# A change to a kernel

A Trainium2 kernel in Tile for eight cores. Each change is traced through the code before it is run; then its result is given, and at the end why.

## The inputs

From the reference program:

~~~python
D_MODEL = 1024
BATCH = 1
SEQ = 2048
DEPTH = 1
GRID_W = 64
CTX_LEN = 256
N_HEADS = 8
HEAD_DIM = 64
D_ATTN = N_HEADS * HEAD_DIM
D_HYENA = 512
HYENA_ORDER = 2
FILTER_HIDDEN = 64
POS_BANDS = 16
POS_FEATS = 1 + 2 * POS_BANDS
DECAY_TARGET = 1e-2
DECAY_FAST_PCT = 0.3
DECAY_SLOW_PCT = 1.5
D_FF = 2816
CONV_WIDTH = 3
WIN_ROWS = 8
WIN_COLS = 16
ROPE_BASE = 10000.0
RMS_EPS = 1e-6
N_BRANCHES = 2
N_MOD = 6
D_IN = 3 * D_ATTN + (HYENA_ORDER + 1) * D_HYENA + N_BRANCHES * D_MODEL
kernel_name = 'hybrid_na_hyena_convffn_dit_block'
~~~

## The kernel

This version passes the check below. Parts that the changes do not touch are left out, as marked.

~~~python
import math
import ml_dtypes
import numpy as np
import concourse.bass as bass
from concourse import mybir
from concourse.libnrt import PhysicalAddress, get_dma_mask_from_physical, logical_to_physical_core_id
BF = mybir.dt.bfloat16
F32 = mybir.dt.float32
AF = mybir.ActivationFunctionType
ALU = mybir.AluOpType
AX = mybir.AxisListType
NPBF = ml_dtypes.bfloat16
# ... lines 13 to 15 left out
T = 256
W = 290
# ... lines 18 to 27 left out
def _consts():
# ... lines 29 to 32 left out
    sq, pq, sk, pk = (np.zeros((128, 128)) for _ in range(4))
    for i in range(64):
        sq[i, i] = 1.0
# ... lines 36 to 88 left out
    fwd = np.stack([np.cos(th), -np.sin(th)], axis=2).astype(NPBF)
# ... lines 90 to 98 left out
    rope = np.stack([np.cos(ang), np.sin(ang)], axis=1)
    rope = np.concatenate([rope, rope], axis=0).astype(NPBF)
# ... lines 101 to 120 left out
    pair = np.zeros((128, 128), np.float32)
    for i in range(128):
        pair[i, i % 64] = 1.0
        pair[i, 64 + i % 64] = 1.0
# ... lines 125 to 132 stand in the diff
    items = sorted([(s, 0, n, x) for n, (s, x) in enumerate(zip(chain, _CHAIN))] + [(s, 1, n, ("gates", n)) for n, s in enumerate(gates)])
    plan = {}
# ... lines 135 to 142 stand in the diff
    C = _consts()
    dram = {k: nc.inline_tensor(v, name="cst_" + k) for k, v in C.items()}
    L = dict(_CONST_LAYOUT)
    out = outs[0]
    cst = tc.alloc_tile_pool(name="cst", bufs=1)
    w8p = tc.alloc_tile_pool(name="w8", bufs=4)
    act = tc.alloc_tile_pool(name="act", bufs=1)
    ps = tc.alloc_tile_pool(name="ps", bufs=1, space=bass.MemoryType.PSUM)
    drp = tc.alloc_tile_pool(name="drp", bufs=1, space=bass.MemoryType.DRAM)
    def mm_ps(name, dtype=F32, shape=None):
        return ps.tile(shape or [128, 512], dtype, name=name, tag="mm", bufs=4)
    def big_ps(name):
        return ps.tile([128, 1024], F32, name=name, tag="big", bufs=2)
# ... lines 156 to 158 left out
    V, S, G, PE = nc.vector, nc.scalar, nc.gpsimd, nc.tensor
# ... lines 160 to 166 left out
    rA, rB, rC = rAt[:], rBt[0:64], rCt[:]
# ... lines 168 to 182 left out
    def a2a(dst, src):
        exchange(dst, src, rearrange="R p S f -> S p R f")
    wt = act.tile([128, 512], BF, name="wt", tag="t1", bufs=4)
    V.memset(wt[:], 0.0)
    def warm(n, t=None):
        t = wt if t is None else t
        p = mm_ps("warm")
        for _ in range(n):
            PE.matmul(p[:], t[:, 0:128], t[:, 0:512], start=True, stop=True)
    RA_ = cst.tile([16, 128], BF, name="RA_", tag="ra")
    RB_ = cst.tile([120, 128], BF, name="RB_")
    def K(name, p0=0, p1=128):
        a, b = L[name]
        return cbt[p0:p1, a:b]
# ... lines 197 to 204 left out
    nc.scalar.dma_start(out=cbt[:, 0:256], in_=dram["cb"][:, 0:256])
    nc.scalar.dma_start(out=xh[1:33, :], in_=ins["ctx"][0])
    colf = cst.tile([128, 4], F32, name="colf")
    nc.scalar.dma_start(out=colf[:], in_=dram["colf"][:])
# ... lines 209 to 211 left out
    wma = act.tile([128, 8, 256], BF, name="wma", tag="FA")
# ... lines 213 to 217 left out
    def load_w(nm, o, parts=1, tag="w8"):
        t = w8p.tile([128, 8, 512], BF, name="w" + nm, tag=tag, bufs=2 if tag == "wx" else None)
        n = 512 // parts
        for h in range(parts):
            nc.sync.dma_start(out=t[:, :, n * h : n * h + n], in_=wi[:, :, 512 * o + n * h : 512 * o + n * h + n])
        wp[nm] = t
# ... lines 224 to 229 stand in the diff
    nc.sync.dma_start(out=RB_[72:120], in_=rows(ins["b_mod"][0, :]))
    for i, nm in enumerate(("norm_mix_pre", "norm_mix_post", "norm_ffn_pre", "norm_ffn_post")):
        nc.sync.dma_start(out=RB_[40 + 8 * i : 48 + 8 * i], in_=rows(ins[nm][0, :]))
    nc.sync.dma_start(out=RB_[0:40], in_=rows(ins["b_in"][0]))
    ident = K("ident")
    ones = K("ones")
    epsc = colf[:, 3:4]
    w1s = cst.tile([67, 128], BF, name="w1s")
    w2s = cst.tile([128, 128], BF, name="w2s")
    w3s = cst.tile([128, 128], BF, name="w3s")
    w3a, w3x = (act.tile([128, 128], BF, name=n, tag="t1", bufs=4) for n in ("w3a", "w3x"))
    sfb = cst.tile([128, 2, 2, 64], BF, name="sfb")
    RC_ = cst.tile([16, 128], BF, name="RC_")
    RD_ = cst.tile([8, 128], BF, name="RD_")
    rp = cst.tile([15, 128], BF, name="rp", tag="rp")
    for t in (w1s, w2s, w3s, w3a, w3x, RC_, RD_, rp):
# ... lines 246 to 248 left out
    for l in range(2):
        nc.gpsimd.dma_start(out=sfb[:, l], in_=two(ins["hy_sin_freq"][0, l : l + 1, :]).broadcast_to([128, 2, 64]))
    for d in range(2):
        c0 = 64 * d
        nc.gpsimd.dma_start(out=w1s[33 * d : 33 * d + 33, c0 : c0 + 64], in_=ins["hy_filt_w1"][0])
    nc.gpsimd.dma_start(out=halves(w1s[66:67, :]), in_=two(ins["hy_filt_b1"][0:1, :]).broadcast_to([1, 2, 64]))
# ... lines 255 to 258 left out
    for d in range(2):
        c0 = 64 * d
# ... lines 261 to 268 left out
    bful = act.tile([128, 15, 64], BF, name="bful")
    bint = act.tile([128, 13, 64], BF, name="bint")
    bed = {i: act.tile([128, 12, 64], BF, name=f"bed{i}") for i in (0, 1, 14, 15)}
# ... lines 272 to 277 left out
    pt = mm_ps("pt", BF, [128, 1024])
# ... lines 279 to 305 left out
    pm = mm_ps("pm")
# ... lines 307 to 312 left out
    warm(1)
    for k in range(8):
        PE.matmul(pss[:, 0:W], ones, sqx[:, k, :], start=(k == 0), stop=(k == 7))
# ... lines 316 to 318 left out
    kr_ = act.tile([128, 2048], BF, name="krt", tag="a1")
    V.memset(kr_[0:64, :], 0.0)
    V.memset(rXt[64:128], 0.0)
    rst = act.tile([128, W], F32, name="rst")
    rsb = act.tile([128, W + 1], BF, name="rsb")
    S.activation(rst[:], pss[:, 0:W], AF.Ln, scale=1.0 / D, bias=epsc)
    S.activation(rsb[:, 1:291], rst[:], AF.Exp, scale=-0.5)
    V.tensor_copy(rsb[:, 0:1], rsb[:, 290:291])
    modA = act.tile([128, 16, 2], F32, name="modA")
    modB = act.tile([128, 32], F32, name="modB")
# ... lines 329 to 335 stand in the diff
    nc.gpsimd.dma_start(out=toe[:], in_=_rd(rpd, 0, [[1, 64], [128, 15], [1, 64]]))
    edge = cst.tile([128, 2], F32, name="edge")
# ... lines 338 to 347 stand in the diff
    nc.sync.dma_start(out=vbias[:], in_=ins["b_in"][0:1, 1024:1536].broadcast_to([128, 512]))
    R2 = cst.tile([128, 128], BF, name="R2", tag="rp")
    R3 = cst.tile([48, 128], BF, name="R3", tag="ra")
    fcw = ins["ffn_conv_w"][0].rearrange("t (a b) -> (t a) b", b=128)
    nc.sync.dma_start(out=R2[:], in_=fcw[0:128])
    nc.sync.dma_start(out=R3[0:4], in_=fcw[128:132])
    nc.sync.dma_start(out=R3[4:48], in_=ins["ffn_conv_b"][0].rearrange("(a b) -> a b", b=128))
# ... lines 355 to 361 stand in the diff
    gates_n = [0]
    def after(ap):
        t = drp.tile(list(ap.shape), BF, name=f"after{gates_n[0]}")
        gates_n[0] += 1
        nc.sync.dma_start(out=t[:], in_=ap)
# ... lines 367 to 372 left out
    def mlp_post(layer, n, p):
        sl = slice(n * 512, n * 512 + 512)
        rn = act.tile([128, 512], F32, name="rn", tag="rr", bufs=2)
        if layer == 0:
            V.tensor_scalar(rn[:], p, MAGIC, None, ALU.add)
        else:
            V.tensor_scalar(rn[:], p, b2c[:, 0:1], MAGIC, ALU.add, ALU.add)
        V.scalar_tensor_tensor(rn[:], rn[:], MAGIC, p, ALU.subtract, ALU.subtract)
# ... lines 381 to 389 stand in the diff
        return pl1[n // 2][:, 512 * (n % 2) : 512 * (n % 2) + 512]
    def l1_mm(n):
# ... lines 392 to 418 stand in the diff
    V.tensor_scalar(qb[:], cols[:, 0:4], 0.125, None, ALU.mult)
    dbg("hT", hT)
    sA = act.tile([128, 8, T], BF, name="sA", tag="sA")
    sB = act.tile([64, 8, T], BF, name="sB", tag="sB")
    sC = act.tile([128, 8, T], BF, name="sC", tag="sC")
    sV = act.tile([128, 8, 2, 64], BF, name="sV", tag="xh")
    sX = act.tile([64, 8, 32], BF, name="sX")
    sU = act.tile([32, 8, 64], BF, name="sU")
    def proj(nm, bc, buf, p0, c1, m):
        p = mm_ps("pj")
        for k in range(8):
            PE.matmul(p[:, 1:c1], wp[nm][:, k, m * 128 : m * 128 + 128], hT[:, k, 1:c1], start=(k == 0), stop=(k == 7))
        proj_post(nm, bc, buf, p0, m, p)
    def proj_post(nm, bc, buf, p0, m, p):
        for h in range(2):
            s = 2 * m + h
            pin = slice(64 * h, 64 * h + 64)
            bias = (qb if nm == "q" else cols)[pin, bc + m : bc + m + 1]
            sc = 0.125 if nm == "q" else 1.0
            pairs = [(buf[p0 : p0 + 64, s, :], p[pin, 1:257])]
            if nm == "k":
                pairs.append((sX[:, s, :], p[pin, 258:W]))
            for o_, i_ in pairs:
                if m % 2 == 0:
                    S.activation(o_, i_, AF.Identity, bias=bias, scale=sc)
                elif nm == "q":
                    V.tensor_scalar(o_, i_, sc, bias, ALU.mult, ALU.add)
                else:
                    V.tensor_scalar(o_, i_, bias, None, ALU.add)
    pvb = big_ps("pvb")
    vps = [pvb[:, 0:512], mm_ps("pj"), pvb[:, 512:1024], mm_ps("pj")]
    for k in range(8):
        for m in range(4):
            PE.matmul(vps[m][:, 1:257], wp["vh"][:, k, m * 128 : m * 128 + 128], hT[:, k, 1:257], start=(k == 0), stop=(k == 7))
# ... lines 453 to 458 stand in the diff
        p = mm_ps("pf")
# ... lines 460 to 466 stand in the diff
            V.tensor_copy(colC[:], pt[:, 0:16])
            V.scalar_tensor_tensor(b2c[:, 0:1], colC[:, 11:12], 1.0 / (2 * math.pi), colC[:, 12:13], ALU.mult, ALU.mult)
            V.tensor_scalar(b2c[:, 1:2], b2c[:, 0:1], SIN2PI, None, ALU.mult)
# ... lines 470 to 475 stand in the diff
    def filt_ex(n):
        exs[n] = ex = act.tile([128, 512], F32, name="ex", tag="rr", bufs=2)
        S.activation(ex[:], iot[:], AF.Exp, scale=dec[:, 1:2], bias=dec[:, 2 + n : 3 + n])
    V.tensor_copy(w3x[64:128, 0:64], w3a[64:128, 0:64])
    V.tensor_copy(w3x[64:128, 64:128], w3s[64:128, 64:128])
    def filt_mm(n):
        sl, ex = slice(n * 512, n * 512 + 512), exs[n]
        p = big_ps("pf3")
        if n < 2:
            PE.matmul(p[:, 0:512], w3s[:], h2[:, sl], start=True, stop=True)
# ... lines 486 to 490 left out
        V.scalar_tensor_tensor(kk[:, sl], p[:, 0:512], colC[:, 8:9], ex[:], ALU.add, ALU.mult)
        if n == 0:
            V.memset(kk[64:128, 0:1], 0.0)
    def filt_abs(n):
# ... lines 495 to 517 stand in the diff
                V.scalar_tensor_tensor(dec[:, 2 + n : 3 + n], dec[:, 1:2], 512.0 * n, dec[:, 2:3], ALU.mult, ALU.add)
            filt_ex(0)
        elif m == 2:
            filt_mm(0)
# ... lines 522 to 526 left out
    kd = drp.tile([2, 64, 2048], BF, name="kd")
    kr = act.tile([128, 16, 128], BF, name="kr", tag="a4")
    def bias_full(a, b):
        p = big_ps("pbz")
        n = (b - a) * 64
        PE.matmul(p[:, 0:n], K("flip", 0, 64), toe[:, a:b, :], start=True, stop=True)
        V.tensor_tensor(
            bful[:, a:b, :],
            p[:, 0:n].rearrange("p (j c) -> p j c", c=64),
# ... lines 536 to 546 stand in the diff
            filt_ex(2)
            filt_abs(1)
        elif m == 1:
            filt_mm(2)
# ... lines 551 to 553 left out
            filt_abs(2)
            bias_full(0, 8)
        else:
            filt_abs(3)
# ... lines 558 to 583 stand in the diff
        V.reciprocal(ksum[:, 1:2], pks[:, 0:1])
        V.tensor_scalar(kb[:], kk[:], ksum[:, 1:2], None, ALU.mult)
# ... lines 586 to 604 stand in the diff
            )
        else:
            for k in range(8):
                for g in range(4):
                    PE.matmul(p[32 * g : 32 * g + 32, 0:128], hT[:, k, c0 : c0 + n], wp["v"][:, k, 128 * g : 128 * g + 128], start=(k == 0), stop=(k == 7))
            for g in range(4):
                V.tensor_tensor(
                    sU[:, 2 * g : 2 * g + 2, :], p[32 * g : 32 * g + 32, 0:128].rearrange("p (s c) -> p s c", s=2),
# ... lines 613 to 621 stand in the diff
        nc.sync.dma_start(out=vx[:, h, :], in_=_rd(rU, 64 * r0, [[64, 4], [512, 32], [1, 64]]))
# ... lines 623 to 676 stand in the diff
    load_w("g2", 8)
    load_w("g3", 9)
    dbg("zz", zz)
    def stage2(src, mats, k0, n, name):
        p = mm_ps(name)
        pv = p[:].rearrange("p (k s c) -> p k s c", k=4, s=2)
        for k in range(n):
            PE.matmul(pv[:, k], mats[:, k0 + k, 0, :], src[:, 1:3, k0 + k, :], start=True, stop=False)
            PE.matmul(pv[:, k], mats[:, k0 + k, 1, :], src[:, 0:2, k0 + k, :], start=False, stop=True)
        return pv
    HA = act.tile([128, 3, 17, 64], BF, name="HA", tag="FA")
    Hs = act.tile([128, 17, 2, 64], BF, name="Hs")
    def s1(g):
        p = mm_ps("pk1")
        for e in range(2):
            PE.matmul(p[:, 204 * e : 204 * e + 204], kr[:, g + e, :], K("s1k"), start=True, stop=True)
        dst_ = HA[:].rearrange("p a b c -> p (a b) c")[:, :, g * 4 : g * 4 + 8].rearrange("p m (e c) -> p e m c", e=2)
        src_ = p[:, 0:408].rearrange("p (e a c) -> p e a c", e=2, c=4)
        if g % 4 == 0:
            S.activation(dst_, src_, AF.Copy)
        else:
            V.tensor_copy(dst_, src_)
    def s2(k0):
        n = min(4, 17 - k0)
        pv = stage2(HA, fwd, k0, n, "pk2")
        if k0 % 8 == 0:
            S.activation(Hs[:, k0 : k0 + n], pv[:, 0:n], AF.Copy)
        else:
            V.tensor_copy(Hs[:, k0 : k0 + n], pv[:, 0:n])
    todo = {}
    def fill(slot):
        for name, *args in FILL.get(slot, ()):
            todo[name](*args)
    gt = act.tile([128, 16, 258], BF, name="gt", tag="f8a")
    def gates(j):
        p = mm_ps("pg")
# ... lines 713 to 719 stand in the diff
    nc.sync.dma_start(out=g2[:], in_=kr_[64:128, 0:8])
    for h in range(2):
        t = w8p.tile([128, 4, D], BF, name="wov", tag="wx", bufs=2)
        for i, nm in enumerate(("w_o_na", "w_o_hy")):
            nc.sync.dma_start(out=t[64 * i : 64 * i + 64], in_=ins[nm][0].rearrange("(r p) n -> p r n", p=64)[:, 4 * h : 4 * h + 4, :])
        wov.append(t)
    wout = []
    for h in range(2):
        t = w8p.tile([128, 8, 512], BF, name="wout", tag="w8")
        nc.sync.dma_start(out=t[:], in_=w8v(ins["w_out"][0])[:, :, 512 * h : 512 * h + 512])
        wout.append(t)
    def mod_b():
        pm = mm_ps("pmb")
        for i in range(4):
            for k in range(8):
                PE.matmul(pm[:, i : i + 1], wmb[:, k, i * 128 : i * 128 + 128], ct[:, 0:1, k], start=(k == 0), stop=(k == 7))
# ... lines 736 to 741 left out
    V.tensor_copy(vm[64:128], vx[0:64, 0:1, :].broadcast_to([64, 12, 64]))
    YS = act.tile([128, 8, 258], BF, name="YS", tag="sq")
    V.memset(YS[:, 0, 0:1], 0.0)
    V.memset(YS[:, 7, 257:258], 0.0)
    st_ = {}
    def geom(i):
# ... lines 748 to 753 stand in the diff
        bt = (bint if inter else bed[i])[:].rearrange("p a b -> p (a b)")
        sp = big_ps("sp")
        q = slice(i * 128, i * 128 + 128)
        PE.matmul(sp[:, 0:512], flat["A"][:, q], kr_[:, k0 : k0 + 512], start=True, stop=True)
        if inter:
            PE.matmul(sp[:, 512:576], flat["A"][:, q], kr_[:, k0 + 512 : k0 + 576], start=True, stop=True)
        PE.matmul(sp[:, nn:tot], flat["A"][:, q], kc, start=True, stop=True)
        mx = act.tile([128, 4], F32, name="mx", bufs=3)
        pr = act.tile([128, 832], BF, name="pr", bufs=2)
        V.tensor_tensor_reduce(sp[:, 0:tot], sp[:, 0:tot], bt[:, 0:tot], 1.0, -3.0e38, ALU.add, ALU.max, mx[:, 3:4])
        V.tensor_scalar(mx[:, 0:1], mx[:, 3:4], -1.0, None, ALU.mult)
        st_[i] = (sp, mx, pr, tot)
    def soft(i):
        sp, mx, pr, tot = st_[i]
        S.activation(pr[:, 0:tot], sp[:, 0:tot], AF.Exp, bias=mx[:, 0:1], accum_out=mx[:, 1:2])
# ... lines 769 to 772 left out
    def chunks_of(i):
        inter, k0, nn = geom(i)
        c = [(c * 128, vs[:, k0 // 128 + c, :]) for c in range(4)]
# ... lines 776 to 788 left out
    def values(i):
        po = mm_ps("po")
# ... lines 791 to 795 left out
        for h in range(2):
            S.activation(YS[0:64, i // 2, 1 + 128 * h : 129 + 128 * h], po[64 * h : 64 * h + 64, 0:128], AF.Copy)
    za = []
    def z1(g):
        if not za:
            za.append(act.tile([128, 3, 17, 64], BF, name="ZA", tag="FA"))
        ZA = za[0]
        p = mm_ps("pz1")
        PE.matmul(p[:, 0:408], zr[:, g, :], K("s1z"), start=True, stop=True)
        o_ = ZA[:].rearrange("p a b c -> p (a b) c")[:, :, g * 8 : g * 8 + 8]
        i_ = p[:, 0:408].rearrange("p (a c) -> p a c", c=8)
        if g % 2:
            V.tensor_copy(o_, i_)
        else:
            S.activation(o_, i_, AF.Copy)
    YA = act.tile([128, 3, 17, 64], BF, name="YA", tag="f8b")
    def z2(k0):
        n = min(4, 17 - k0)
# ... lines 814 to 828 stand in the diff
        n = min(4, 17 - k0)
        pv = stage2(YA, inv, k0, n, "pz3")
        S.activation(Bv[:, k0 : k0 + n], pv[:, 0:n, 0, :].rearrange("p k (g c) -> p k g c", c=4), AF.Copy)
        a = 1 if k0 == 0 else 0
        if k0 < 16:
            V.tensor_copy(Bv[:, 16 + k0 + a : 16 + k0 + n], pv[:, a:n, 1, :].rearrange("p k (g c) -> p k g c", c=4))
    BT = act.tile([128, 16, 128], BF, name="BT", tag="a4")
    def z4(h):
        p = mm_ps("pbt", BF, [128, 1024])
        for g in range(8):
            gg = 8 * h + g
            PE.transpose(p[:, g * 128 : g * 128 + 128], Bs[:, gg].rearrange("p j c -> p (j c)"), ident)
# ... lines 841 to 847 stand in the diff
            n = (2 * q + h) * 4
            PE.matmul(p[64 * h : 64 * h + 64, :], K("e4"), BT[:, n : n + 4, :], start=True, stop=True)
        for h in range(2):
            n = (2 * q + h) * 4
            S.activation(y4[:, n : n + 4, :], p[64 * h : 64 * h + 64, :].rearrange("p (g m) -> p g m", g=4), AF.Copy)
    def z6():
        nc.sync.dma_start(out=_rd(yd, 0, [[128, 64], [4 * 2048, 16], [1, 128]]), in_=y4[:])
        nc.sync.dma_start(out=yc[64:128, :], in_=yd[:])
    def z7():
        V.tensor_tensor(
            YS[64:128, :, 1:257],
            yc[64:128, :].rearrange("p (s t) -> p s t", s=8),
            cC[64:128, :].rearrange("p (s t) -> p s t", s=8),
            ALU.mult,
        )
        halos(slice(64, 128))
        a2a(YR[64:128], YS[64:128])
    def halos(p):
        V.tensor_copy(YS[p, 1:8, 0], YS[p, 0:7, 256])
        V.tensor_copy(YS[p, 0:7, 257], YS[p, 1:8, 1])
    mcb = act.tile([128, 8], BF, name="mcb")
    def mods():
        V.tensor_tensor(modB[:], mallB[:].rearrange("p r i -> p (r i)"), cols[:, 88:120], ALU.add)
        V.tensor_tensor(mc[:, 2], modB[:, 0:8], cols[:, 48:56], ALU.mult)
        V.scalar_tensor_tensor(mc[:, 3], modB[:, 16:24], 1.0, cols[:, 56:64], ALU.add, ALU.mult)
        V.tensor_tensor(mc[:, 4], modB[:, 24:32], cols[:, 64:72], ALU.mult)
# ... lines 874 to 881 stand in the diff
        if i < 16:
            scores(i)
        fill((i, 0))
        if i >= 2:
# ... lines 886 to 893 left out
    halos(slice(0, 64))
    a2a(YR[0:64], YS[0:64])
    mid.__exit__(None, None, None)
    dbg("YR", YR)
    TOKS = [(0, 2, 0), (64, 2, 512), (128, 2, 1024), (192, 4, 1536), (224, 4, 1792)]
    GR = {}
    for N, tag in ((2, "zr"), (4, "rV")):
        M, per = 128 // N, 8 // N
        GR[N] = act.tile([128, 128 * per], BF, name=f"GR{N}", tag=tag)
        p = mm_ps("pgr")
        for k in range(8):
            g, o = k // per, k % per * 128
            PE.matmul(p[M * g : M * g + M, o : o + 128], mcb[:, k : k + 1].broadcast_to([128, M]), ident, start=True, stop=True)
# ... lines 907 to 910 left out
    def load_up(c):
        wu = w8p.tile([128, 8, 2, 256], BF, name="wu", tag="wx" if c in (2, 3, 8, 9) else "w8", bufs=2 if c in (2, 3, 8, 9) else None)
# ... lines 913 to 925 left out
    def merge_k(k):
        pa, pb = mm_ps("pa"), mm_ps("pb")
        for r in range(8):
            PE.matmul(pa[:, 0:NH], wov[r // 4][0:64, r % 4, k * 128 : k * 128 + 128], YR[0:64, r, :], start=(r == 0), stop=(r == 7))
            PE.matmul(pb[:, 0:NH], wov[r // 4][64:128, r % 4, k * 128 : k * 128 + 128], YR[64:128, r, :], start=(r == 0), stop=(r == 7))
        m1 = act.tile([128, 2, NH], BF, name="m1", tag="t2", bufs=2)
        V.tensor_tensor(m1[:, 0, :], pa[:, 0:NH], gt[:, k, :], ALU.mult)
        V.tensor_tensor(m1[:, 1, :], pb[:, 0:NH], gt[:, 8 + k, :], ALU.mult)
# ... lines 934 to 939 stand in the diff
    shb = act.tile([128, 8], BF, name="shb")
    V.tensor_copy(shb[:], modB[:, 8:16])
    def shift_mm():
        p = mm_ps("pwb")
# ... lines 944 to 947 left out
    def scale_w(k):
        S.activation(wus[:, k], wu0[:, k], AF.Copy, scale=mc[:, 3, k : k + 1])
# ... lines 950 to 959 left out
    sq = act.tile([128, 8, W], BF, name="sq2", tag="sq")
    oT = act.tile([128, 8, NH], BF, name="oT", tag="a3")
    pss = mm_ps("pss2")
# ... lines 963 to 989 left out
    sq = act.tile([128, 8, W], BF, name="sq3", tag="sq")
# ... lines 991 to 1020 left out
    rinv = act.tile([128, NH], F32, name="rinv", tag="t2", bufs=2)
    S.activation(rinv[:], rst2[0][:, 0:NH], AF.Exp, scale=0.5)
    rbe = act.tile([128, NH], BF, name="rbe", tag="t2", bufs=2)
    G.tensor_copy(rbe[:], rb[:, 0:NH])
    G.tensor_tensor(rbe[:, 0:258:257], rbe[:, 0:258:257], edge[:], ALU.mult)
    h2T = act.tile([128, 8, NH], BF, name="h2T", tag="hT")
    def shift(k):
        if k in (2, 4, 6):
            S.activation(h2T[:, k, :], h2T[:, k, :], AF.Identity, scale=mc[:, 3, k : k + 1], bias=modB[:, 8 + k : 9 + k])
        else:
            V.tensor_scalar(h2T[:, k, :], h2T[:, k, :], mc[:, 3, k : k + 1], modB[:, 8 + k : 9 + k], ALU.mult, ALU.add)
# ... lines 1032 to 1038 left out
            shift(k - 1)
        if k >= 2:
            ends(k - 2)
    S.preload_act_table_set("gelu_apprx_tanh_and_others")
    us = act.tile([128, 4, NH], F32, name="us", tag="a3")
    for i, t in enumerate(tiles0):
        V.scalar_tensor_tensor(us[:, i, :], rinv[:], wub[:, i : i + 1], t[:, 0:NH], ALU.mult, ALU.add)
        G.tensor_tensor(us[:, i, :], us[:, i, :], rbe[:], ALU.mult)
    wu1 = load_up(1)
    pu2 = big_ps("pu2")
    tiles1 = [mm_ps("pu"), mm_ps("pu"), pu2[:, 0:512], pu2[:, 512:1024]]
    for k in range(8):
        for i, t in enumerate(tiles1):
            h, v = i // 2, i % 2
            PE.matmul(t[:, 0:NH], wu1[:, k, v, h * 128 : h * 128 + 128], h2T[:, k, :], start=(k == 0), stop=(k == 7))
    ggs = [act.tile([128, 8, T], BF, name="gg", tag="r" + n) for n in "BCA"]
    gg = lambda j: ggs[j // 8][:, j % 8, :]
    held = []
    def up_post(ps2, jt):
        col = lambda v, t: fcol[:, 44 * t + jt + 22 * v : 44 * t + jt + 22 * v + 1]
        u1 = [act.tile([128, T], F32, name="u1", tag="t1", bufs=4) for _ in range(2)]
        u2 = [act.tile([128, T], BF, name="u2", bufs=4) for _ in range(2)]
        for v, p in enumerate(ps2):
            S.activation(u1[v][:], p[:, 1:257], AF.Identity, scale=col(v, 1), bias=col(v, 3))
        gelu()
        for v, p in enumerate(ps2):
            V.scalar_tensor_tensor(u1[v][:], p[:, 0:256], col(v, 0), u1[v][:], ALU.mult, ALU.add)
        for v, p in enumerate(ps2):
            V.scalar_tensor_tensor(u2[v][:], p[:, 2:258], col(v, 2), u1[v][:], ALU.mult, ALU.add)
# ... lines 1068 to 1130 left out
    with tc.collective(replica_groups=RG, sems=len(TOKS), shared_outs=[t[:] for t in allo]) as cc2:
        def row_done(b, acc, t0, st):
            t_0, N, c0 = TOKS[b]
# ... lines 1134 to 1143 left out
        for b, (t_0, N, c0) in enumerate(TOKS):
# ... lines 1145 to 1155 left out
            t0 = act.tile([128, 512], BF, name="t0", tag="t1", bufs=4)
# ... lines 1157 to 1161 left out
        for arm in tc.SwitchCoreId([mybir.EngineType.Pool, mybir.EngineType.SP]):
# ... lines 1163 to 1165 left out
            for sem, (dst_, src_, _) in zip(cc2.sems, pieces):
# ... lines 1167 to 1170 left out
            if rank == 0:
                senders = [logical_to_physical_core_id(arm.logical + i, arm.node_id_4) for i in range(8)]
                inc = sum(get_dma_mask_from_physical(i, first).bit_count() for i in senders)
                for sem, (dst_, _, stores) in zip(cc2.sems, pieces):
# ... lines 1175 to 1180 left out
def _rd(t, off, ap):
    a = t[:]
    return bass.AP(tensor=a.tensor, offset=a.offset + off, ap=ap)
~~~

## The check

Each version is built for the chip and then run in the instruction-level simulator with its race detector on. The run must end, and the outputs must be finite and agree with the reference within bounds. A version can fail by a data race, a semaphore race, a deadlock, NaN or inf, wrong values, a read of memory that it has not written, or a refusal by the build. The simulator fills memory that was never written with NaN and refuses most reads of bytes that still belong to an earlier tile. Tile gives a tile its slot at its first write; tiles of one tag take their slots in the order in which the code first writes them, while other ready work may be reordered; a deadlock over slots is found when the kernel is built. The race detector takes semaphore waits and drains, with what follows from them, as order. Queue order serves between TensorE's matmuls and transposes, except in the row-tile case below; on another engine it does not order a compute instruction's write after an earlier compute instruction's read, whatever the distance. It also counts as data races, when nothing orders them, two engines on one PSUM bank and 32-partition quadrant, reads included; two matmuls from different row tiles of one tiling mode into one bank and quadrant; and two Pool instructions in which different Q7 cores both read or both write the same 16 partitions, the cores being counted from each operand's start partition. A wait on an engine's compute instruction covers its earlier compute instructions. Most reads of SBUF or PSUM bytes last written under another tensor's name are refused, padding included.

## Change 1, to the kernel above

~~~diff
--- before.py
+++ after.py
@@ -125,8 +125,9 @@
     return dict(cb=cb, fwd=fwd, inv=inv, rope=rope, zf=zf, edge=edge, colf=colf, pair=pair, quad=np.tile(np.eye(32, dtype=np.float32), (4, 4)))
 _CHAIN = (
     [("s1", g) for g in range(0, 16, 2)] + [("s2", k) for k in range(0, 17, 4)]
-    + [("z1", g) for g in range(8)] + [("z2", k) for k in range(0, 17, 4)] + [("edges",), ("modb",)] + [("z3", k) for k in range(0, 17, 4)]
-    + [("z4", 0), ("z4", 1), ("z5", 0), ("z5", 1), ("z6",), ("mods",), ("z7",)]
+    + [("z1", g) for g in range(8)] + [("z2", k) for k in range(0, 17, 4)]
+    + [("xp", m) for m in range(4)] + [("edges",), ("modb",)] + [("z3", k) for k in (4, 8, 0, 16, 12)]
+    + [("x0", 0), ("x0", 2), ("z4", 0), ("z4", 1), ("z5", 0), ("z5", 1), ("z6",), ("mods",), ("z7",)]
 )
 _SLOTS = ["mid", "hs", "pre"] + [(i, h) for i in range(18) for h in range(2)] + ["post"]
 def _fill(chain, gates):
@@ -135,8 +136,8 @@
     for s, _, _, x in items:
         plan.setdefault(_SLOTS[s], []).append(x)
     return plan
-CH = [0, 0, 0, 0, 0, 0, 0, 0, 1, 1, 1, 1, 1, 4, 4, 6, 7, 8, 8, 8, 8, 10, 13, 14, 17, 17, 17, 17, 18, 20, 24, 24, 24, 26, 27, 29, 30, 30, 31, 37]
-GA = [0, 7, 13, 17, 18, 18, 21, 21, 22, 29, 31, 33, 34, 37, 38, 39]
+CH = [3, 3, 4, 5, 5, 6, 7, 7, 9, 10, 11, 11, 12, 13, 13, 14, 15, 15, 16, 17, 17, 19, 19, 20, 21, 22, 10, 12, 14, 15, 25, 26, 21, 23, 24, 25, 26, 23, 27, 29, 29, 30, 31, 31, 33, 36]
+GA = [2, 4, 6, 8, 16, 18, 20, 22, 28, 30, 32, 33, 34, 36, 38, 39]
 FILL = _fill(CH, GA)
 def kernel(tc, ins, outs):
     nc = tc.nc
@@ -224,6 +225,7 @@
     wp["vh"] = w8p.tile([128, 8, 512], BF, name="wvh", tag="w8")
     def vh_half(h):
         nc.sync.dma_start(out=wp["vh"][:, :, 256 * h : 256 * h + 256], in_=wi[:, :, 2560 + 256 * h : 2816 + 256 * h])
+    vh_half(0)
     zft = act.tile([67, 1024], F32, name="zft", tag="f8a")
     zf = zft[:]
     nc.sync.dma_start(out=zf, in_=dram["zf"][:])
@@ -329,7 +331,7 @@
     rpd = drp.tile([15, 128], BF, name="rpd")
     nc.gpsimd.dma_start(out=rpd[:], in_=rp[:])
     cw, cbv = ins["hy_conv_w"], ins["hy_conv_b"]
-    for r, lo, c0 in ((0, 1024, 0), (0, 0, 64), (4, 512, 0)):
+    for r, lo, c0 in ((0, 1024, 0), (0, 512, 64), (4, 0, 0)):
         nc.gpsimd.dma_start(out=RD_[r : r + 3, c0 : c0 + 64], in_=cw[0, :, bass.ds(gp * 64 + lo, 64)])
         nc.gpsimd.dma_start(out=RD_[r + 3 : r + 4, c0 : c0 + 64], in_=cbv[0:1, bass.ds(gp * 64 + lo, 64)])
     toe = cst.tile([64, 15, 64], BF, name="toe")
@@ -338,10 +340,8 @@
     nc.gpsimd.dma_start(out=edge[:], in_=dram["edge"][bass.ds(gp, 1), :].broadcast_to([128, 2]))
     gate = drp.tile([128, 4], F32, name="gate")
     nc.sync.dma_start(out=gate[:], in_=msend[:])
-    vh_half(0)
     vh_half(1)
-    load_w("x0", 3, 2)
-    load_w("x1", 4)
+    load_w("x1", 4, 2)
     pair = cst.tile([128, 128], F32, name="pair")
     nc.sync.dma_start(out=pair[:], in_=dram["pair"][:])
     vbias = cst.tile([128, 512], BF, name="vbias")
@@ -355,7 +355,6 @@
     nc.sync.dma_start(out=cbt[:, 256:ncb], in_=dram["cb"][:, 256:ncb])
     load_w("q", 0)
     load_w("k", 1, tag="wx")
-    load_w("v", 2, tag="wx")
     ci = act.tile([128, 2, 17, 2, 128], BF, name="ci", tag="ci")
     fwd, inv = ci[:, 0], ci[:, 1]
     rope = act.tile([128, 2, 2048], BF, name="rope", tag="f8b")
@@ -381,9 +380,6 @@
         bias = b2c[:, 1:2] if layer else 0.0
         S.activation((h1 if layer == 0 else h2)[:, sl], rn[:], AF.Sin, scale=-SIN2PI, bias=bias)
     cols = cst.tile([128, 120], F32, name="cols")
-    pt = mm_ps("pt2", BF, [128, 1024])
-    PE.transpose(pt[:, 0:120], RB_[:], ident[0:120, 0:120])
-    V.tensor_copy(cols[:], pt[:, 0:120])
     hT = act.tile([128, 8, W], BF, name="hT", tag="hT")
     pl1 = []
     def l1p(n):
@@ -392,27 +388,29 @@
         if n % 2 == 0:
             pl1.append(big_ps("pf1"))
         PE.matmul(l1p(n), w1f[:], zf[:, n * 512 : n * 512 + 512], start=True, stop=True)
+    pt = mm_ps("pt2", BF, [128, 1024])
+    PE.transpose(pt[:, 0:120], RB_[:], ident[0:120, 0:120])
+    V.tensor_copy(cols[:], pt[:, 0:120])
     for n in range(2):
         l1_mm(n)
-    warm(4)
-    for k in range(8):
+    def norm_x(k):
         V.tensor_tensor(hT[:, k, :], xT[:, k, 0:W], rsb[:, 0:W], ALU.mult)
+    for k in range(4):
+        norm_x(k)
     mall_v = mall[:].rearrange("p r (i j) -> p (r i) j", j=2)
     V.tensor_tensor(modA[:], mall_v, cols[:, 72:88].rearrange("p (i o) -> p i o", o=1).broadcast_to([128, 16, 2]), ALU.add)
     mc = act.tile([128, 7, 8], F32, name="mc")
     gpre = cols[:, 40:48]
     V.scalar_tensor_tensor(mc[:, 0], modA[:, 8:16, 0], 1.0, gpre, ALU.add, ALU.mult)
-    V.scalar_tensor_tensor(mc[:, 1], modA[:, 8:16, 1], 1.0, gpre, ALU.add, ALU.mult)
     for k in range(8):
+        if k < 4:
+            norm_x(4 + k)
         if k % 3 == 2:
             S.activation(hT[:, k, 0:258], hT[:, k, 0:258], AF.Identity, scale=mc[:, 0, k : k + 1], bias=modA[:, k, 0:1])
         else:
             V.tensor_scalar(hT[:, k, 0:258], hT[:, k, 0:258], mc[:, 0, k : k + 1], modA[:, k, 0:1], ALU.mult, ALU.add)
     for n in range(2):
         mlp_post(0, n, l1p(n))
-    hc = hT[:, :, 258:W]
-    G.tensor_tensor(hc, hc, mc[:, 1].rearrange("p (k o) -> p k o", o=1).broadcast_to([128, 8, W - 258]), ALU.mult)
-    G.tensor_tensor(hc, hc, modA[:, 0:8, 1:2].broadcast_to([128, 8, W - 258]), ALU.add)
     gbh = act.tile([128, 16], F32, name="gbh")
     V.tensor_scalar(gbh[:], cols[:, 24:40], 0.5, None, ALU.mult)
     qb = act.tile([128, 4], F32, name="qb")
@@ -453,6 +451,10 @@
     w2f = act.tile([128, 128], F32, name="w2f")
     for m in range(4):
         proj_post("vh", 20, sC, 0, m, vps[m])
+    hc = hT[:, :, 258:W]
+    V.scalar_tensor_tensor(mc[:, 1], modA[:, 8:16, 1], 1.0, gpre, ALU.add, ALU.mult)
+    V.tensor_tensor(hc, hc, mc[:, 1].rearrange("p (k o) -> p k o", o=1).broadcast_to([128, 8, W - 258]), ALU.mult)
+    V.tensor_tensor(hc, hc, modA[:, 0:8, 1:2].broadcast_to([128, 8, W - 258]), ALU.add)
     V.scalar_tensor_tensor(w2f[:], w2s[:], 1.0 / (2 * math.pi), sfb[:, 1].rearrange("p a b -> p (a b)"), ALU.mult, ALU.mult)
     colC = cst.tile([128, 16], F32, name="colC")
     def mlp(n):
@@ -460,7 +462,7 @@
         PE.matmul(p[:], w2f[:], h1[:, n * 512 : n * 512 + 512], start=True, stop=True)
         mlp_post(1, n, p[:])
     for m in range(4):
-        proj("x0", 12, sC, 64, 257, m)
+        proj("x1", 16, sC, 64, 257, m)
         if m == 0:
             pt = mm_ps("pt3", BF, [128, 1024])
             PE.transpose(pt[:, 0:16], RC_[:], ident[0:16, 0:16])
@@ -470,6 +472,9 @@
         if m >= 2:
             mlp(m - 2)
     a2a(rC, sC[:])
+    after(sC[64:128, 7, 0:8])
+    load_w("v", 2, tag="wx")
+    nc.sync.dma_start(out=rope[:], in_=dram["rope"][:])
     kk = act.tile([128, 2048], BF, name="kk", tag="cC")
     ksum = act.tile([128, 8], F32, name="ksum")
     exs = {}
@@ -495,23 +500,23 @@
         sl = slice(n * 512, n * 512 + 512)
         ab = act.tile([128, 512], BF, name="ab", tag="t2", bufs=2)
         S.activation(ab[:], kk[:, sl], AF.Abs, accum_out=ksum[:, 2 + n : 3 + n])
-    for m in range(4):
-        proj("x1", 16, sB, 0, 257, m)
-        if m == 0:
-            after(sB[:, 0, 0:8])
-            nc.sync.dma_start(out=rope[:], in_=dram["rope"][:])
-    a2a(rB, sB[:])
     dec = act.tile([128, 8], F32, name="dec")
+    colD = cst.tile([128, 8], F32, name="colD")
+    pt = mm_ps("pt5", BF, [128, 1024])
+    PE.transpose(pt[:, 0:8], RD_[:], ident[0:8, 0:8])
+    V.tensor_copy(colD[:], pt[:, 0:8])
+    dg = act.tile([128, 3, 128], BF, name="dg")
+    for j in range(3):
+        G.tensor_scalar(dg[:, j, :], ident, colD[:, j : j + 1], None, ALU.mult)
+    dgb = act.tile([64, 3, 64], BF, name="dgb")
+    for j in range(3):
+        G.tensor_scalar(dgb[:, j, :], ident[0:64, 0:64], colD[0:64, 4 + j : 5 + j], None, ALU.mult)
     for m in range(4):
         proj("q", 0, sA, 0, 257, m)
         if m == 0:
-            after(sA[0:64, 0, 0:8])
-            nc.sync.dma_start(out=fwd, in_=dram["fwd"][:])
-            wmb = w8p.tile([128, 8, 512], BF, name="wmb", tag="w8")
-            load_w("g0", 6)
             S.preload_act_table_set("exp_and_others")
-            S.activation(dec[:, 0:1], colC[:, 9:10], AF.Abs)
         if m == 1:
+            V.scalar_tensor_tensor(dec[:, 0:1], colC[:, 9:10], -1.0, colC[:, 9:10], ALU.mult, ALU.max)
             V.tensor_tensor(dec[:, 1:2], dec[:, 0:1], colf[:, 1:2], ALU.mult)
             V.tensor_tensor(dec[:, 2:3], dec[:, 0:1], colf[:, 2:3], ALU.mult)
             for n in range(1, 4):
@@ -536,11 +541,11 @@
             K("colmask").rearrange("p (o c) -> p o c", o=1).broadcast_to([128, b - a, 64]),
             ALU.add,
         )
-    def bias_edge(i):
+    def bias_edge(i, copy=lambda o_, i_: S.activation(o_, i_, AF.Copy)):
         for h in range(2):
             r = 2 * i + h
             o = 7 - r if i < 2 else 31 - r
-            S.activation(bed[i][64 * h : 64 * h + 64, 0:8, :], bful[64 * h : 64 * h + 64, o : o + 8, :], AF.Copy)
+            copy(bed[i][64 * h : 64 * h + 64, 0:8, :], bful[64 * h : 64 * h + 64, o : o + 8, :])
     for m in range(4):
         proj("k", 4, sA, 64, W, m)
         if m == 0:
@@ -558,26 +563,9 @@
             bias_full(8, 15)
     a2a(rA, sA[:])
     a2a(rX, sX[:])
+    after(sX[:, 7, 0:8])
+    load_w("g0", 6)
     V.tensor_reduce(ksum[:, 0:1], ksum[:, 2:6], AX.X, ALU.add)
-    fcol = act.tile([128, 176], F32, name="fcol")
-    p = mm_ps("pfc", BF, [128, 1024])
-    PE.transpose(p[:, 0:128], R2[:], ident)
-    PE.transpose(p[:, 128:176], R3[:], ident[0:48, 0:48])
-    V.tensor_copy(fcol[:], p[:, 0:176])
-    colD = cst.tile([128, 8], F32, name="colD")
-    pt = mm_ps("pt5", BF, [128, 1024])
-    PE.transpose(pt[:, 0:8], RD_[:], ident[0:8, 0:8])
-    S.activation(colD[:], pt[:, 0:8], AF.Copy)
-    dg = act.tile([128, 3, 128], BF, name="dg")
-    for j in range(3):
-        S.activation(dg[:, j, :], ident, AF.Copy, scale=colD[:, j : j + 1])
-    dgb = act.tile([64, 3, 64], BF, name="dgb")
-    for j in range(3):
-        S.activation(dgb[:, j, :], ident[0:64, 0:64], AF.Copy, scale=colD[0:64, 4 + j : 5 + j])
-    for i in (0, 1):
-        bias_edge(i)
-    S.activation(bint[0:64, 0:8, :], bful[0:64, 3:11, :], AF.Copy)
-    S.activation(bint[64:128, 1:9, :], bful[64:128, 3:11, :], AF.Copy)
     def norm_filter():
         pks = big_ps("pks")
         PE.matmul(pks[:, 0:1], pair[:], ksum[:, 0:1], start=True, stop=True)
@@ -586,19 +574,62 @@
         V.scalar_tensor_tensor(kb[0:64, 0:1], kk[0:64, 0:1], ksum[0:64, 1:2], colC[0:64, 10:11], ALU.mult, ALU.add)
         nc.gpsimd.dma_start(out=kd[:].rearrange("d c t -> (d c) t"), in_=kb[:])
     flat = {n: t.rearrange("p r t -> p (r t)") for n, t in (("A", rA), ("B", rB), ("C", rC))}
+    zz = act.tile([64, 2048], BF, name="zz", tag="FA")
+    cC = act.tile([128, 2048], BF, name="cCt", tag="sC")
+    def conv(taps, p, u, n):
+        t0 = n * 512
+        for j, o in ((1, 0), (0, -1), (2, 1)):
+            a = 1 if n == 0 and j == 0 else 0
+            b = 511 if n == 3 and j == 2 else 512
+            yield lambda j=j, o=o, a=a, b=b: PE.matmul(
+                p[:, a:b], taps[:, j, :], u[:, t0 + a + o : t0 + b + o], start=(j == 1), stop=(j == 2)
+            )
+    def conv_c(n):
+        p = mm_ps("pcv")
+        for f in conv(dg, p[:], flat["C"], n):
+            f()
+        sl = slice(512 * n, 512 * n + 512)
+        S.activation(cC[0:64, sl], p[0:64, :], AF.Identity, bias=colD[0:64, 3:4])
+        V.scalar_tensor_tensor(zz[:, sl], p[64:128, :], colD[64:128, 3:4], cC[0:64, sl], ALU.add, ALU.mult)
+    for n in range(4):
+        conv_c(n)
+        if n == 0:
+            norm_filter()
+    zd = drp.tile([64, 2048], BF, name="zd")
+    nc.sync.dma_start(out=zd[:], in_=zz[:])
+    for d in range(2):
+        nc.sync.dma_start(out=kr[64 * d : 64 * d + 64], in_=_rd(kd, d * 64 * 2048, [[128, 64], [4 * 2048, 16], [1, 128]]))
+    zr = act.tile([128, 8, 128], BF, name="zr", tag="zr")
+    nc.sync.dma_start(out=zr[:], in_=_rd(zd, 0, [[128, 128], [8 * 2048, 8], [1, 128]]))
     rts = {}
     def rotate_in(n):
         sl = slice(n * 512, n * 512 + 512)
         rts[n] = rt = act.tile([128, 2, 512], BF, name="rt", tag="rr", bufs=2)
         V.tensor_tensor(rt[:, 0, :], flat["A"][:, sl], rope[:, 0, sl], ALU.mult)
         V.tensor_tensor(rt[:, 1, :], flat["A"][:, sl], rope[:, 1, sl], ALU.mult)
+    def rotate(n):
+        sl, rt = slice(n * 512, n * 512 + 512), rts[n]
+        p = mm_ps("prt")
+        for c, (qw, kw) in enumerate((("sq", "sk"), ("pq", "pk"))):
+            for h, nm in ((64, qw), (0, kw)):
+                PE.matmul(p[h : h + 64, :], K(nm)[:, 0:64], rt[:, c, :], start=(c == 0), stop=(c == 1))
+        S.activation(flat["A"][64:128, sl], p[64:128, :], AF.Copy)
+        S.activation(kr_[64:128, sl], p[0:64, :], AF.Copy)
+    def conv_b(n):
+        p = mm_ps("pcb")
+        for fs in zip(*(conv(dgb, p[64 * h : 64 * h + 64, :], flat["B"], n + h) for h in range(2))):
+            for f in fs:
+                f()
+        for h in range(2):
+            sl = slice(512 * (n + h), 512 * (n + h) + 512)
+            S.activation(cC[64:128, sl], p[64 * h : 64 * h + 64, :], AF.Identity, bias=colD[0:64, 7:8])
+    for n in range(2):
+        rotate_in(n)
     for a, (c0, n) in enumerate(((258, 32), (1, 128), (129, 128))):
         p = mm_ps("pjv")
         if a:
             for k in range(8):
                 PE.matmul(p[:], hT[:, k, c0 : c0 + n], wp["v"][:, k, :], start=(k == 0), stop=(k == 7))
-                if a == 1 and k == 1:
-                    norm_filter()
             V.tensor_tensor(
                 sV[:, :, a - 1, :], p[:].rearrange("p (s c) -> p s c", s=8),
                 vbias[:].rearrange("p (s c) -> p s c", s=8), ALU.add,
@@ -613,9 +644,20 @@
                     vbias[32 * g : 32 * g + 32, 128 * g : 128 * g + 128].rearrange("p (s c) -> p s c", s=2), ALU.add,
                 )
             a2a(rU[:], sU[:])
+            for i in (0, 1):
+                bias_edge(i, G.tensor_copy)
+            G.tensor_copy(bint[0:64, 0:8, :], bful[0:64, 3:11, :])
+            G.tensor_copy(bint[64:128, 1:9, :], bful[64:128, 3:11, :])
+        rotate(a)
+        if a < 2:
+            rotate_in(a + 2)
+    rotate(3)
+    fcol = act.tile([128, 176], F32, name="fcol")
+    p = mm_ps("pfc", BF, [128, 1024])
+    PE.transpose(p[:, 0:128], R2[:], ident)
+    PE.transpose(p[:, 128:176], R3[:], ident[0:48, 0:48])
+    V.tensor_copy(fcol[:], p[:, 0:176])
     exchange(rV[:].rearrange("p r a c -> p r (a c)"), sV[:].rearrange("p r a c -> p r (a c)"), rearrange="R p S f -> S p R f")
-    for d in range(2):
-        nc.gpsimd.dma_start(out=kr[64 * d : 64 * d + 64], in_=_rd(kd, d * 64 * 2048, [[128, 64], [4 * 2048, 16], [1, 128]]))
     vx = act.tile([128, 4, 64], BF, name="vx")
     V.memset(vx[0:64, 3, :], 0.0)
     for h, r0 in enumerate((0, 4, 2)):
@@ -623,54 +665,10 @@
     nc.sync.dma_start(out=vx[64:128, 3, :], in_=_rd(rU, 64 * 6, [[64, 2], [512, 32], [1, 64]]))
     w8v = lambda src: src.rearrange("(k p) n -> p k n", p=128)
     kc = rXt[:].rearrange("p r t -> p (r t)")
-    def rotate(n):
-        sl, rt = slice(n * 512, n * 512 + 512), rts[n]
-        p = mm_ps("prt")
-        for c, (qw, kw) in enumerate((("sq", "sk"), ("pq", "pk"))):
-            for h, nm in ((64, qw), (0, kw)):
-                PE.matmul(p[h : h + 64, :], K(nm)[:, 0:64], rt[:, c, :], start=(c == 0), stop=(c == 1))
-        S.activation(flat["A"][64:128, sl], p[64:128, :], AF.Copy)
-        S.activation(kr_[64:128, sl], p[0:64, :], AF.Copy)
-    cC = act.tile([128, 2048], BF, name="cCt", tag="cC")
-    def conv(taps, p, u, n):
-        t0 = n * 512
-        for j, o in ((1, 0), (0, -1), (2, 1)):
-            a = 1 if n == 0 and j == 0 else 0
-            b = 511 if n == 3 and j == 2 else 512
-            yield lambda j=j, o=o, a=a, b=b: PE.matmul(
-                p[:, a:b], taps[:, j, :], u[:, t0 + a + o : t0 + b + o], start=(j == 1), stop=(j == 2)
-            )
-    def conv_c(n):
-        p = mm_ps("pcv")
-        for f in conv(dg, p[:], flat["C"], n):
-            f()
-        S.activation(cC[:, 512 * n : 512 * n + 512], p[:], AF.Identity, bias=colD[:, 3:4])
-    zz = act.tile([64, 2048], BF, name="zz", tag="sB")
-    def conv_b(n):
-        p = mm_ps("pcb")
-        for fs in zip(*(conv(dgb, p[64 * h : 64 * h + 64, :], flat["B"], n + h) for h in range(2))):
-            for f in fs:
-                f()
-        for h in range(2):
-            sl = slice(512 * (n + h), 512 * (n + h) + 512)
-            V.scalar_tensor_tensor(zz[:, sl], p[64 * h : 64 * h + 64, :], colD[0:64, 7:8], cC[0:64, sl], ALU.add, ALU.mult)
-    for n in range(2):
-        rotate_in(n)
-    conv_c(0)
-    conv_c(1)
-    conv_b(0)
-    for n in range(2):
-        rotate(n)
-        rotate_in(n + 2)
-        conv_c(n + 2)
-    conv_b(2)
-    for n in range(2, 4):
-        rotate(n)
-    zd = drp.tile([64, 2048], BF, name="zd")
-    nc.gpsimd.dma_start(out=zd[:], in_=zz[:])
-    zr = act.tile([128, 8, 128], BF, name="zr", tag="zr")
-    nc.gpsimd.dma_start(out=zr[:], in_=_rd(zd, 0, [[128, 128], [8 * 2048, 8], [1, 128]]))
     after(zr[:, 0, 0:8])
+    nc.sync.dma_start(out=fwd, in_=dram["fwd"][:])
+    load_w("x0", 3)
+    wmb = w8p.tile([128, 8, 512], BF, name="wmb", tag="w8")
     load_w("g1", 7)
     nc.sync.dma_start(out=wmb[:], in_=wmv[:, :, bass.ds(pid * 512 + 2048, 512)])
     nc.sync.dma_start(out=inv, in_=dram["inv"][:])
@@ -713,7 +711,7 @@
         for k in range(8):
             PE.matmul(p[:, 0:258], wp[f"g{j // 4}"][:, k, (j % 4) * 128 : (j % 4) * 128 + 128], hT[:, k, 0:258], start=(k == 0), stop=(k == 7))
         S.activation(gt[:, j, :], p[:, 0:258], AF.Tanh, scale=0.5, bias=gbh[:, j : j + 1])
-        V.tensor_scalar(gt[:, j, :], gt[:, j, :], 0.5, 0.5, ALU.mult, ALU.add)
+        G.tensor_scalar(gt[:, j, :], gt[:, j, :], 0.5, 0.5, ALU.mult, ALU.add)
     todo["gates"] = gates
     wov = []
     g2 = drp.tile([64, 8], BF, name="gate2")
@@ -748,6 +746,10 @@
         inter = 2 <= i <= 13
         k0 = 128 * (i - 2) if inter else (0 if i < 2 else 1536)
         return inter, k0, 576 if inter else 512
+    def xp(m):
+        proj("x0", 12, sB, 0, 257, m)
+        if m == 3:
+            a2a(rB, sB[:])
     def scores(i):
         inter, k0, nn = geom(i)
         tot = nn + 256
@@ -814,15 +816,16 @@
         pv = stage2(za[0], fwd, k0, n, "pz2")
         zs = act.tile([128, 4, 2, 64], BF, name="zs", tag="t1", bufs=4)
         S.activation(zs[:, 0:n], pv[:, 0:n], AF.Copy)
-        t1 = act.tile([128, 4, 2, 64], BF, name="tz1", tag="t2", bufs=2)
-        t2 = act.tile([128, 4, 2, 64], BF, name="t2", bufs=2)
+        E, tg = (G, "t2") if k0 in (0, 12) else (V, "t1")
+        t1 = act.tile([128, 4, 2, 64], BF, name="tz1", tag=tg, bufs=4 if tg == "t1" else 2)
+        t2 = act.tile([128, 4, 2, 64], BF, name="tz2", tag=tg, bufs=4 if tg == "t1" else 2)
         hr = Hs[:, k0 : k0 + n, 0:1, :].broadcast_to([128, n, 2, 64])
         hi = Hs[:, k0 : k0 + n, 1:2, :].broadcast_to([128, n, 2, 64])
-        G.tensor_tensor(t1[:, 0:n], zs[:, 0:n], hr, ALU.mult)
-        G.tensor_tensor(t2[:, 0:n], zs[:, 0:n], hi, ALU.mult)
-        G.tensor_tensor(YA[:, 1, k0 : k0 + n, :], t1[:, 0:n, 0, :], t2[:, 0:n, 1, :], ALU.subtract)
-        G.tensor_tensor(YA[:, 2, k0 : k0 + n, :], t1[:, 0:n, 1, :], t2[:, 0:n, 0, :], ALU.add)
-        G.tensor_scalar(YA[:, 0, k0 : k0 + n, :], YA[:, 2, k0 : k0 + n, :], -1.0, None, ALU.mult)
+        E.tensor_tensor(t1[:, 0:n], zs[:, 0:n], hr, ALU.mult)
+        E.tensor_tensor(t2[:, 0:n], zs[:, 0:n], hi, ALU.mult)
+        E.tensor_tensor(YA[:, 1, k0 : k0 + n, :], t1[:, 0:n, 0, :], t2[:, 0:n, 1, :], ALU.subtract)
+        E.tensor_tensor(YA[:, 2, k0 : k0 + n, :], t1[:, 0:n, 1, :], t2[:, 0:n, 0, :], ALU.add)
+        E.tensor_scalar(YA[:, 0, k0 : k0 + n, :], YA[:, 2, k0 : k0 + n, :], -1.0, None, ALU.mult)
     Bs = act.tile([128, 16, 32, 4], BF, name="Bs", tag="sA")
     Bv = Bs[:].rearrange("p g j c -> p j g c")
     def z3(k0):
@@ -841,7 +844,7 @@
         V.tensor_copy(BT[:, 8 * h : 8 * h + 8, :], p[:].rearrange("p (g m) -> p g m", g=8))
     y4 = act.tile([64, 16, 128], BF, name="y4", tag="sB")
     yd = drp.tile([64, 2048], BF, name="yd")
-    yc = act.tile([128, 2048], BF, name="yc", tag="sC")
+    yc = act.tile([128, 2048], BF, name="yc", tag="cC")
     def z5(q):
         p = mm_ps("py4")
         for h in range(2):
@@ -874,8 +877,8 @@
         V.tensor_copy(mcb[:], mc[:, 4])
     def edges():
         for i in (14, 15):
-            bias_edge(i)
-    todo.update(s1=s1, s2=s2, z1=z1, z2=z2, z3=z3, z4=z4, z5=z5, z6=z6, z7=z7, edges=edges, modb=mod_b, mods=mods)
+            bias_edge(i, G.tensor_copy)
+    todo.update(xp=xp, x0=conv_b, s1=s1, s2=s2, z1=z1, z2=z2, z3=z3, z4=z4, z5=z5, z6=z6, z7=z7, edges=edges, modb=mod_b, mods=mods)
     for slot in _SLOTS[0:3]:
         fill(slot)
     for i in range(18):
@@ -934,6 +937,7 @@
         V.tensor_tensor(mT[:, k, :], m1[:, 0, :], m1[:, 1, :], ALU.add)
     def wout_mm(p, j, k):
         PE.matmul(p, wout[j // 4][:, k, (j % 4) * 128 : (j % 4) * 128 + 128], mT[:, k, :], start=(k == 0), stop=(k == 7))
+    after(YS[0:64, 7, 249:257])
     wu0 = load_up(0)
     wus = act.tile([128, 8, 2, 256], BF, name="wus", tag="f8b")
     wub = act.tile([128, 4], F32, name="wub")
~~~

### Trace

1. Hunks in order.
   - `_CHAIN`, `CH`, `GA`: adds four `xp`, two `x0`, a new `z3` order, new slots.
   - `vh_half(0)` moves up; the first `load_w("x0")` goes, and x1 is loaded in two parts.
   - `RD_`: the offsets 0 and 512 swap places.
   - `load_w("v")` and the rope load move after `a2a(rC)`.
   - The `cols` transpose moves below `l1_mm`'s definition; `norm_x` is split; the `hc` scaling moves after the vh post-processing, from G to V.
   - `sC[64:128]` now holds x1; `sB` is filled late by `xp` with x0.
   - `colD`, `dg`, `dgb` move up, onto V and G; `dec` takes its absolute value by V.
   - `bias_edge` gets a copy argument; the `bint` copies go to G.
   - `zz` goes to tag FA, `cC` to tag sC; `conv_c` now forms `zz` itself; `conv_b` writes `cC[64:128]`.
   - The rotate steps move into the `pjv` loop; `kr`, `zd`, `zr` go by sync DMA.
   - x0, fwd and wmb are loaded after `after(zr...)`; the gates' affine goes to G; `z2` splits between G and V; `yc` goes to tag cC; an `after(YS...)` is added.

2. Plan lengths. `_CHAIN` has 8+5+8+5+4+2+5+2+2+2+3 = 46 entries: s1, s2, z1, z2, xp, edges/modb, z3, x0, z4, z5, z6/mods/z7. `CH` counts 46 and `GA` 16, so `zip` drops nothing. The largest index is 39, and `_SLOTS` has 3+36+1 = 40.

3. Does the reordered `z3` read `YA` early? z2 of 0, 4, 8, 12, 16 lies at 19, 19, 20, 21, 22. z3(4) is at 21, z3(8) at 23, z3(0) at 24, z3(16) at 25, z3(12) at 26. `stage2` reads only `src[:, 1:3, k0 + k, :]` and `src[:, 0:2, k0 + k, :]`, its own k range, and each range is written first. `Bv` gets j 0..15, 16 and 17..31 before z4 at 29.

4. Is the x0/x1 swap consistent? `RD_` now gives (0, 1024, 0), (0, 512, 64), (4, 0, 0): taps for v, x1 and x0. `proj("x1", 16, sC, 64, ...)` fills C's upper half and `proj("x0", 12, sB, 0, ...)` fills B. `zz` becomes conv(x1) times conv(v), and z7 multiplies by conv(x0) in `cC[64:128]`. This is the old product.

5. Slots of w8 (bufs=4). First writes run vh, x1, q, g0, x0, g1, wmb, g2, g3, wout, wout. x0, g1, wmb take the slots of vh, x1, q. g2 needs g0 done (gates 0 to 3, index 8), g3 needs x0 done (xp(3) at index 15), the wouts need g1 (22) and wmb (modb, 26). None of these printed consumers reads data loaded later than its own weights in that list. The body of `exchange` is left out, so its queue is not judged.

6. Other tags. FA runs wma, `zz`, HA, ZA; `zz` ends at the zd store, and HA is first written by s1 at index 3. sC runs `sC`, `cC`; the a2a and `after(sC[64:128, 7, 0:8])` only read the first and Tile's release waits for them. cC runs `kk`, `yc`; the last printed read of `kk` is in `norm_filter`, long before z6. sB runs `sB`, `y4`, written at indices 10 and 30. No cycle shows.

7. `hT`. Trip k=0 normalizes k=4, and trip k=3 normalizes k=7; trip 4 then modulates a block already written. The context columns 258:W are scaled after the vh matmuls, which read `1:257`; the k projection and U matmuls that read 258:W come later. Order holds.

8. New operands on G. `ident`, `colD`, `bful`, `bed`, `bint`, `gt` and the z2 tiles are all SBUF tiles. `colD` reaches SBUF through `V.tensor_copy(colD[:], pt[:, 0:8])`, so G never touches PSUM.

9. The new `conv_c` instruction:
   `V.scalar_tensor_tensor(zz[:, sl], p[64:128, :], colD[64:128, 3:4], cC[0:64, sl], ALU.add, ALU.mult)`.
   Operands: in0 `p[64:128]` is in PSUM from partition 64. The pointer scalar `colD[64:128, 3:4]` is a cst tile in SBUF, starting at partition 64. in1 `cC[0:64, sl]` is an act tile in SBUF, starting at partition 0. Output `zz` starts at 0. Is a 64/0 pair of SBUF inputs allowed? The Trainium skill's VectorE page says that the compiler back end compares the start partitions of the SBUF inputs of a `scalar_tensor_tensor`, pointer scalar included, and refuses it with NCC_IBIR297 when they differ. Its exception is a pointer scalar lying in PSUM, which `colD` is not. Here 64 and 0 differ on all four trips n=0..3.

10. Does the removed form differ? It read `p[64 * h : ...]`, `colD[0:64, 7:8]` and `cC[0:64, sl]`, both SBUF inputs at 0. The kept line in `norm_filter` has `kk[0:64...]`, `ksum[0:64...]`, `colC[0:64...]`, all at 0. z7's `tensor_tensor` has `yc` and `cC` both at 64. So the mismatch is new with this change.

11. Is `conv_b` hit as well? `S.activation(cC[64:128, sl], p[64 * h ...], AF.Identity, bias=colD[0:64, 7:8])` runs on ScalarE with a PSUM input; the quoted check names VectorE operations only. `dec`'s `scalar_tensor_tensor` takes `colC[:, 9:10]` twice from partition 0. z2's V form uses `zs`, `Hs`, `t1` at partition 0.

12. Rotate. `rr` has two bufs: rotate_in(0), (1), then rotate(0), rotate_in(2), rotate(1), rotate_in(3), rotate(2), rotate(3). Each new `rt` follows the last read of the one two before it.

13. Weighing. Schedule, slots, swap and order close on the printed lines. The one fault is the `scalar_tensor_tensor` in `conv_c`, whose SBUF scalar and SBUF tensor start at partitions 64 and 0. It does not depend on any schedule and is met at build time, before simulation. The forecast is a refusal by the build.

Verdict before the run: the build refuses it (chance of passing: 9 in 100).

### Result

The version passed the check.

## Why change 1 passed

A near version deadlocked:

~~~text
concourse.bass_interp.DeadlockException: Deadlock detected!
Tile ZA_997 (needed by I-1000, InstActivation from kernel.py::809) is waiting for a slot of tag 'FA' of pool 'act' (bufs=1); all of that tag's slots are held by HA_866.
Tile pk2_1040 (needed by I-1041, InstMatmult from kernel.py::679) is waiting for a slot of tag 'mm' of pool 'ps' (bufs=4); all of that tag's slots are held by pg_1001, pk2_1020, pk2_1030, pz1_998.
Tile wg3_864 (needed by I-865, InstDMACopy from kernel.py::223) is waiting for a slot of tag 'w8' of pool 'w8' (bufs=4); all of that tag's slots are held by wg1_858, wg2_862, wmb_857, wx0_855.
[cut]
~~~

From that version to this one (the hunks that bear on the fault; 12 others are left out):

~~~diff
--- before.py
+++ after.py
@@ -137,6 +137,6 @@
         plan.setdefault(_SLOTS[s], []).append(x)
     return plan
-CH = [3, 3, 5, 5, 6, 7, 7, 8, 9, 9, 9, 10, 10, 8, 9, 10, 11, 11, 12, 12, 13, 13, 14, 15, 16, 17, 14, 16, 19, 21, 23, 25, 18, 20, 22, 24, 27, 25, 27, 28, 29, 30, 31, 31, 33, 37]
-GA = [2, 4, 6, 8, 10, 12, 14, 16, 18, 20, 22, 26, 30, 34, 38, 39]
+CH = [3, 3, 4, 5, 5, 6, 7, 7, 9, 10, 11, 11, 12, 13, 13, 14, 15, 15, 16, 17, 17, 19, 19, 20, 21, 22, 10, 12, 14, 15, 25, 26, 21, 23, 24, 25, 26, 23, 27, 29, 29, 30, 31, 31, 33, 36]
+GA = [2, 4, 6, 8, 16, 18, 20, 22, 28, 30, 32, 33, 34, 36, 38, 39]
 FILL = _fill(CH, GA)
 def kernel(tc, ins, outs):
~~~

The easiest place to break is tag `FA`, one slot, which passes from `HA` to `ZA`. `s2` reads `HA` until its fifth call, and `z1(0)` makes the first write to `ZA`. The `CH` line keeps this right: s2 sits at 9, 10, 11, 11, 12 and z1 starts at 13, so every reader of `HA` precedes the write of `ZA`. Before change 1 the figures were 1 (all five s2) and 4.

The near version's `CH` put z1(0) at 8 and s2 at 9, 9, 9, 10, 10. The message shows the result. I-1000, an activation, waits for `FA`, held by HA_866. The matmul of `pk2_1040`, which must run before `HA` is free, waits for a `mm` slot. The four are held by pz1_998, pg_1001, pk2_1020 and pk2_1030. pz1_998 is emptied by z1's own copy, the stalled one. By the plan the other holders are likely gates(3), s2(0) and s2(4), with the ScalarE reads of gates(3) and s2(0) likely queued behind it; s2(4)'s copy is on VectorE, and the message is cut before it could show what holds that one. wg3 waiting for a `w8` slot is likely a consequence, since of the last readers of the four holders even the earliest, gates(7), stood at 16.

The deciding rule, that a one-slot tag frees only when its earlier tile's readers are done, comes from the code's `tag="FA"` and the message.

The trace in hindsight. Step 9 went wrong. It quoted the `scalar_tensor_tensor` with `colD[64:128, 3:4]` and `cC[0:64, sl]` and assumed that the back end's start-partition comparison would refuse this build. The version built and passed, so the page's NCC_IBIR297 statement and the result disagree: the check builds each version for the chip, and that build did not refuse this one. Nothing printed says why. The same page's hang model needs two SBUF tensor inputs in different quadrants. Here one tensor is in PSUM and `colD` is a pointer scalar, so the instruction is not such an A. The step left this out, and step 13 took the refusal as its forecast, which the verdict put at 9 in 100 for a pass.

Step 6 listed "wma, `zz`, HA, ZA" and closed with "No cycle shows" without setting the last s2 index, 12, beside the first z1 index, 13. Both stand in the printed `CH`, and that comparison is what separates this version from the near one. Steps 2 to 5 hold on a recount.

To carry over. When a change moves entries of a slot plan, compare for each one-slot tag the index of the last reader of the old tile with that of the first writer of the new one, and check that the work between does not need PSUM slots held by the stalled writer or by work queued behind it.
